# A change to a kernel

A Trainium2 kernel in raw Bass. Each change is traced through the code before it is run; then its result is given, and at the end why.

## The inputs

From the reference program:

~~~python
D_MODEL = 1024
BATCH = 1
SEQ = 256
DEPTH = 2
HEAD_DIM = 64
EPS = 1e-6
N_BRANCH = 3
CONV_WIDTH = D_MODEL
CONV_KERNEL = 31
RET_HEADS = 4
RET_QK_DIM = D_MODEL // RET_HEADS
RET_V_DIM = 2 * RET_QK_DIM
RET_CHUNK = 128
RET_THETA = 10000.0
ATTN_HEADS = D_MODEL // HEAD_DIM
ATTN_KV_HEADS = 4
ATTN_WINDOW = 128
ATTN_BLOCK = 128
ROPE_THETA = 500000.0
ROPE_DIM = HEAD_DIM // 4
IN_SPLITS = (
    2 * CONV_WIDTH,
    CONV_WIDTH,
    RET_HEADS * RET_QK_DIM,
    RET_HEADS * RET_QK_DIM,
    RET_HEADS * RET_V_DIM,
    RET_HEADS * RET_V_DIM,
    ATTN_HEADS * HEAD_DIM,
    ATTN_KV_HEADS * HEAD_DIM,
    ATTN_KV_HEADS * HEAD_DIM,
    ATTN_HEADS * HEAD_DIM,
    N_BRANCH * D_MODEL,
)
IN_WIDTH = sum(IN_SPLITS)
D_MIX = D_MODEL
N_Q_HEADS = 8
N_KV_HEADS = 2
GQA_GROUP = N_Q_HEADS // N_KV_HEADS
D_ATTN = N_Q_HEADS * HEAD_DIM
D_KV = N_KV_HEADS * HEAD_DIM
WINDOW = 128
ATT_BLOCK = 128
N_BUCKETS = 32
MAX_DISTANCE = 128
D_CONV = D_MIX // 4
CONV_WIDTH_2 = 3
def setup_inputs(seed=0):
    out = dict(first_inputs(seed))
    for name, value in second_inputs(seed + 1).items():
        if name != "x":
            out[name + "_2"] = value
    return out
def setup_inputs(seed=0):
    import zlib
    import numpy as np
    out = dict(_drawn_inputs(seed))
    spreads = {}
    factors = {'conv_b': 4.766,
     'conv_ln_g': 7.603,
     'conv_ln_b': 8.0,
     'q_norm_g': 8.0,
     'k_norm_g': 8.0,
     'attn_sink': 8.0,
     'norm1_g_2': 6.029,
     'norm2_g_2': 8.0,
     'q_norm_g_2': 8.0,
     'k_norm_g_2': 8.0,
     'attn_sink_2': 22.073,
     'sgu_b_2': 8.0,
     'out_norm_g_2': 6.944}
    for name, (base, spread) in spreads.items():
        noise = np.random.default_rng([zlib.crc32(name.encode()), seed]).standard_normal(out[name].shape)
        drawn = base * np.exp(spread * noise) if base else spread * noise
        out[name] = __import__('jax').numpy.asarray(drawn.astype(out[name].dtype))
    for name, factor in factors.items():
        out[name] = (out[name] * factor).astype(out[name].dtype)
    return out
~~~

## The kernel

This version passes the check below. Parts that the changes do not touch are left out, as marked.

~~~python
import numpy as np
from contextlib import ExitStack
import concourse.bass as bass
from concourse import mybir
F32 = mybir.dt.float32
F32R = mybir.dt.float32r
U32 = mybir.dt.uint32
ACT = mybir.ActivationFunctionType
ALU = mybir.AluOpType
AX = mybir.AxisListType
P = 128
DEPTH = 2
# ... lines 13 to 123 left out
class Steps:
# ... lines 125 to 130 left out
    def wait(self, n=None):
        self.engine.wait_ge(self.sem, self.n if n is None else n)
# ... lines 133 to 135 left out
def arena(nc, base):
    at = [base]
    def place(name, shape, dtype=F32, offset=None):
# ... lines 139 to 141 left out
        if offset is None:
# ... lines 143 to 149 left out
CONSTS = dict(ident=128, cosr=256, sinr=256, mask=512, pos=512, neg=512, cosa=16, sina=16, iota=128, caus=128)
# ... lines 151 to 165 left out
def first_layer(nc, env, l, inp):
# ... lines 167 to 170 left out
    n1 = COFF["iota"][0]
# ... lines 172 to 217 left out
    with ExitStack() as cx:
        psA = cx.enter_context(nc.psum_tensor("f_psA", [P, 4, CH], F32))
        psS = cx.enter_context(nc.psum_tensor("f_psS", [P, 4, CH], F32))
        names = """in_x in_par in_bg raw0 raw1 hi_ready lo_ready unit_done acc_read small_ready small_read
            dve_step pool_step const_ready par_ready x_sq x_rstd x_norm h_hi_ready tanh_ready g_t
# ... lines 223 to 225 left out
        S = {n: cx.enter_context(nc.semaphore("f_" + n)) for n in names}
# ... lines 227 to 249 left out
        with nc.Block() as block:
# ... lines 251 to 271 left out
            def _(pe):
# ... lines 273 to 292 left out
                for s in steps:
# ... lines 294 to 307 left out
                    elif kind == "A":
# ... lines 309 to 317 left out
                        for v in range(s["nu"]):
# ... lines 319 to 322 left out
                            for t in range(NT):
                                for k in range(4):
                                    kt = (4 * v + k) % KT
                                    ts_ = slice(t * P, (t + 1) * P)
# ... lines 327 to 359 left out
                    elif name == "attn_start":
                        def scores(p):
                            if p:
                                pe.wait_ge(S["s_masked"], p)
                            for hh in range(2):
                                r = slice(64 * hh, 64 * hh + 64)
# ... lines 366 to 435 left out
            def _(act):
                converted = [0]
                def heads(upto):
                    while converted[0] <= min(upto, U1 - 1):
# ... lines 440 to 443 left out
                        nc.scalar.activation(w_hi[:, u % NW, :], raw[:, u % NRAW, :], ACT.Copy).then_inc(S["hi_ready"], 1)
                        converted[0] += 1
                def half_tanh(n):
# ... lines 447 to 449 left out
                    nc.scalar.activation(tmp[:, q % 4, :], psA[:, n % 4, :], ACT.Tanh, scale=0.5).then_inc(S["tanh_ready"], 1)
                def cast_heads(first, dst, banks):
                    for b in range(banks):
                        act.wait_ge(S["small_ready"], first + b + 1)
                        nc.scalar.activation(dst[:, 2 * b:2 * b + 2, :], psS[:, (first + b) % 4, :].rearrange("p (a n) -> p a n", a=2),
                                             ACT.Copy, scale=0.5).then_inc(S["act_hi"], 1)
# ... lines 456 to 461 left out
                for kt in range(KT):
                    act.wait_ge(S["small_ready"], small["norm"] + kt // 2 + 1)
                    nc.scalar.activation(h_hi[:, kt, :], psS[:, (small["norm"] + kt // 2) % 4, (kt % 2) * T:(kt % 2 + 1) * T],
                                         ACT.Copy, scale=par["norm_g"][:, kt:kt + 1]).then_inc(S["h_hi_ready"], 1)
                asq = 0
                for s in steps:
# ... lines 468 to 487 left out
                    elif name in ("g0", "g1", "g2"):
                        for t in range(NT):
                            act.wait_ge(S["acc_read"], n + t + 1)
                            g = tg[:, t, j * CH:(j + 1) * CH]
                            nc.scalar.activation(g, g, ACT.Tanh, scale=0.5).then_inc(S["g_t"], 1)
# ... lines 493 to 497 left out
                    elif name == "conv_scale":
# ... lines 499 to 501 left out
                        nc.scalar.activation(tmpx8, cy[:, :, :], ACT.Tanh, scale=0.5).then_inc(S["conv_t"], 1)
                        act.wait_ge(S["conv_p"], 1)
                        nc.scalar.activation(a_hi[:, :, :], cy[:, :, :], ACT.Copy, scale=0.25).then_inc(S["act_hi"], 1)
                    elif name in ("tq", "tk"):
                        m = small[f"tq{j}" if name == "tq" else "tk"]
                        dst = qT if name == "tq" else kT
                        for b in range(2):
# ... lines 509 to 511 left out
                            nc.scalar.activation(dst[:, k:k + 2, :].rearrange("p a n -> p (a n)"), psS[:, (m + b) % 4, :], ACT.Copy).then_inc(S["small_read"], 1)
                    elif name == "rv":
                        act.wait_ge(S["unit_done"], s["u"] + s["nu"])
                        act.wait_ge(S["act_lo"], 1)
                        for t in range(NT):
                            act.wait_ge(S["acc_read"], n + t)
                            nc.scalar.activation(rv[:, t, j * CH:(j + 1) * CH], psA[:, (n + t) % 4, :], ACT.Copy).then_inc(S["acc_read"], 1)
                    elif name == "attn_start":
                        def exps(p):
                            act.wait_ge(S["s_negmax"], p + 1)
                            for i in range(4):
                                row = sm[:, p % 2, i * T:(i + 1) * T]
                                c = 4 * p + i
                                ins = nc.scalar.activation(row, row, ACT.Exp, bias=NMX[:, c:c + 1], accum_out=SUM[:, c:c + 1])
# ... lines 526 to 532 left out
                    elif name == "attn_probs":
# ... lines 534 to 536 left out
                        for hh in range(2):
                            nc.scalar.activation(pt[:, hh, :], psS[:, 2 + hh, :], ACT.Copy).then_inc(S["pt_read"], 1)
# ... lines 539 to 555 left out
            def _(pool):
                own = Steps(pool, S["pool_step"])
                def rstd(dst, src, width, scale, done):
                    own.link(nc.gpsimd.tensor_scalar(dst, src, scale, EPS, ALU.mult, ALU.add))
# ... lines 560 to 568 left out
                def modulation(u):
# ... lines 570 to 575 left out
                    by_c = env["c_act"][:, :].rearrange("p (k n) -> p k n", n=1).to_broadcast([P, KT, 256])
# ... lines 577 to 595 left out
            def _(dve):
                own = Steps(dve, S["dve_step"])
# ... lines 598 to 654 left out
                bc8 = lambda ap: ap.rearrange("p (o n) -> p o n", o=1).to_broadcast([P, KT, T])
                def rotate_heads(x, t, heads_):
                    cos = con["cosa"][:, 8 * t:8 * t + 8].rearrange("p (a b n) -> p a b n", a=1, b=1).to_broadcast([P, heads_, 2, 8])
                    sin = con["sina"][:, 8 * t:8 * t + 8].rearrange("p (a b n) -> p a b n", a=1, b=1).to_broadcast([P, heads_, 2, 8])
# ... lines 659 to 667 left out
                for s in steps:
# ... lines 669 to 689 left out
                    elif name in ("aq", "akv"):
# ... lines 691 to 696 left out
                        for t in range(NT):
                            i = asq - NT + t
                            gain = (par["qg"] if nh == 8 else par["kg"]).rearrange("p (h n) -> p h n", h=1).to_broadcast([P, nh, 64])
# ... lines 700 to 706 left out
                            r = ARS[:, 8 * i:8 * i + nh].rearrange("p (h n) -> p h n", n=1).to_broadcast([P, nh, 64])
# ... lines 708 to 716 left out
                    elif name in ("rq", "rk"):
                        dst = rqT if name == "rq" else rkT
                        cos = con["cosr"].rearrange("p (a n) -> p a n", a=1).to_broadcast([P, 2, T])
                        sin = con["sinr"].rearrange("p (a n) -> p a n", a=1).to_broadcast([P, 2, T])
# ... lines 721 to 774 left out
                    elif name == "attn_start":
                        def masked(p):
# ... lines 777 to 779 left out
                            mask = con["mask"].rearrange("p (a n) -> p a n", a=1).to_broadcast([P, 2, CH])
# ... lines 781 to 785 left out
                            ns = NSINK[:, 2 * p:2 * p + 2].rearrange("p (h t) -> p h t", t=1).to_broadcast([P, 2, NT])
# ... lines 787 to 791 left out
                    elif name == "attn_values":
                        c = slice(4 * j, 4 * j + 4)
# ... lines 794 to 868 left out
NE = 128
# ... lines 870 to 896 left out
def prepare(nc, env, inp):
# ... lines 898 to 904 left out
    with ExitStack() as cx:
        psb = cx.enter_context(nc.psum_tensor("p_psb", [P, H2, CH], F32))
        names = "in_c in_rel x_copied c_tanh_ready c_sum c_ready neg_row bias_mm bias_rows bias_out".split()
        S = {n: cx.enter_context(nc.semaphore("p_" + n)) for n in names}
        with nc.Block() as block:
# ... lines 910 to 916 left out
            def _(act):
                act.dma_start(c_in[:, :], inp["c"]).then_inc(S["in_c"], 16)
                act.wait_ge(S["in_c"], 16)
                nc.scalar.activation(c_tanh[:, :], c_in[:, :], ACT.Tanh, scale=0.5).then_inc(S["c_tanh_ready"], 1)
# ... lines 921 to 927 left out
            def _(pe):
                pe.wait_ge(S["in_rel"], 32)
                pe.wait_ge(S["neg_row"], 1)
                for h in range(H2):
                    last = nc.tensor.matmul(psb[:, h, 0:BIAS_N], rel[0:33, h:h + 1].to_broadcast([33, P]), pick[0:33, :], start=True, stop=True)
# ... lines 933 to 944 left out
def second_mixer(nc, env, l, inp):
# ... lines 946 to 950 left out
    iota = pb("s_iota", [P, P])
# ... lines 952 to 994 left out
    with ExitStack() as cx:
        psA = cx.enter_context(nc.psum_tensor("s_psA", [P, 4, CH], F32))
        psS = cx.enter_context(nc.psum_tensor("s_psS", [P, 4, CH], F32))
        names = """in_x in_par in_bias raw0 raw1 hi_ready lo_ready unit_done acc_read small_ready small_read
            dve_step pool_step const_ready in_parts0 in_parts1 in_parts2 in_parts3 mod_mm mod_here x_sq x_rstd x_norm h_hi_ready h_lo_ready a_sq a_ss a_rstd a_qn
# ... lines 1000 to 1002 left out
        S = {n: cx.enter_context(nc.semaphore("s_" + n)) for n in names}
# ... lines 1004 to 1012 left out
        with nc.Block() as block:
            @block.sync
            def _(sp):
                sp.dma_start(Xr[:, :, :], x_dram).then_inc(S["in_x"], 16)
                n1 = COFF["iota"][0]
# ... lines 1018 to 1022 left out
                sp.dma_start(iota[:, :], inp["consts"][:, n1:n1 + P]).then_inc(S["in_par"], 16)
# ... lines 1024 to 1041 left out
            def _(pe):
# ... lines 1043 to 1046 left out
                def two_tiles(m, tile, ready=None):
# ... lines 1048 to 1063 left out
                for s in steps:
# ... lines 1065 to 1098 left out
                    elif name == "mix":
# ... lines 1100 to 1118 left out
                        def scores(p):
                            if p:
                                pe.wait_ge(S["s_masked"], 2 * p)
                            for hh in range(2):
                                r = slice(64 * hh, 64 * hh + 64)
# ... lines 1124 to 1127 left out
                        for p in range(4):
# ... lines 1129 to 1140 left out
                            v = slice((p // 2) * 64, (p // 2) * 64 + 64)
# ... lines 1142 to 1149 left out
                        for c in range(KT):
                            last = nc.tensor.matmul(psS[:, c // 4, (c % 4) * P:(c % 4 + 1) * P], G1[:, c:c + 1].to_broadcast([P, P]), ident[:, :],
# ... lines 1152 to 1164 left out
            def _(act):
                converted = [0]
                def heads(upto):
                    while converted[0] <= min(upto, U2 - 1):
# ... lines 1169 to 1172 left out
                        nc.scalar.activation(w_hi[:, u % NW, :], raw[:, u % NRAW, :], ACT.Copy).then_inc(S["hi_ready"], 1)
                        converted[0] += 1
                def h_heads(first, gain, shift):
                    for kt in range(KT):
                        act.wait_ge(S["small_ready"], first + kt // 2 + 1)
                        nc.scalar.activation(h_hi[:, kt, :], psS[:, (first + kt // 2) % 4, (kt % 2) * T:(kt % 2 + 1) * T], ACT.Identity,
                                             scale=gain[:, kt:kt + 1], bias=shift[:, kt:kt + 1]).then_inc(S["h_hi_ready"], 1)
# ... lines 1180 to 1187 left out
                for s in steps:
# ... lines 1189 to 1197 left out
                    elif name == "mix":
# ... lines 1199 to 1204 left out
                        def exps(p):
                            act.wait_ge(S["s_negmax"], p + 1)
                            for t in range(NT):
                                for hh in range(2):
                                    row = sm[:, p % 2, hh * 384:hh * 384 + P] if t == 0 else sm[:, p % 2, hh * 384 + P:hh * 384 + 384]
                                    c = 4 * p + 2 * t + hh
                                    ins = nc.scalar.activation(row, row, ACT.Exp, bias=NMX[:, c:c + 1], accum_out=SUM[:, c:c + 1])
                            ins.then_inc(S["s_exp"], 1)
                            for hh in range(2):
                                c = slice(4 * p + hh, 4 * p + hh + 3, 2)
# ... lines 1215 to 1217 left out
                        for p in range(4):
# ... lines 1219 to 1223 left out
                            for hh in range(2):
                                nc.scalar.activation(pt[:, hh, :], psS[:, 2 + hh, 0:384], ACT.Copy).then_inc(S["pt_read"], 1)
                        act.wait_ge(S["c_n"], 1)
                        for k in range(2):
                            nc.scalar.activation(a_hi[:, 4 + k, :], cy[:, k, :], ACT.Copy, scale=par["gain"][:, 4 + k:5 + k]).then_inc(S["a_hi_ready"], 1)
# ... lines 1229 to 1234 left out
                        for i in range(3):
                            act.wait_ge(S["small_ready"], small["tm"] + i + 1)
                            for kk in range(2):
                                kt = (0, 2, 6)[i] + kk
                                nc.scalar.activation(a_hi[:, kt, :], psS[:, (small["tm"] + i) % 4, kk * T:(kk + 1) * T], ACT.Copy,
                                                     scale=par["gain"][:, kt:kt + 1]).then_inc(S["a_hi_ready"], 1)
# ... lines 1241 to 1247 left out
            def _(pool):
                own = Steps(pool, S["pool_step"])
                def rstd(dst, src, width, scale, done):
                    own.link(nc.gpsimd.tensor_scalar(dst, src, scale, EPS, ALU.mult, ALU.add))
# ... lines 1252 to 1272 left out
            def _(dve):
                own = Steps(dve, S["dve_step"])
# ... lines 1275 to 1313 left out
                V.tensor_tensor(sgw[:, :, :], sgw[:, :, :], caus[:, :].rearrange("p (a n) -> p a n", a=1).to_broadcast([P, 4, P]),
# ... lines 1315 to 1317 left out
                for s in steps:
# ... lines 1319 to 1323 left out
                    if name in ("q", "kvsu"):
# ... lines 1325 to 1331 left out
                        for t in range(NT):
                            i = i0 + t
                            gain = (par["qg"] if nh == 8 else par["kg"]).rearrange("p (h n) -> p h n", h=1).to_broadcast([P, nh, 64])
# ... lines 1335 to 1342 left out
                            r = ARS[:, at[i]:at[i] + nh].rearrange("p (h n) -> p h n", n=1).to_broadcast([P, nh, 64])
# ... lines 1344 to 1351 left out
                    elif name == "sv":
# ... lines 1353 to 1355 left out
                        V.tensor_tensor(sv[:, :, :].rearrange("p t (g n) -> p (t g) n", n=64), x,
                                        GSS.rearrange("p (g n) -> p g n", n=1).to_broadcast([P, 8, 64]), ALU.subtract).then_inc(S["acc_read"], 1)
# ... lines 1358 to 1377 left out
                    elif name == "mix":
# ... lines 1379 to 1389 left out
                        V.tensor_tensor(x, x, GRS.rearrange("p (g n) -> p g n", n=1).to_broadcast([P, 8, 64]), ALU.mult).then_inc(S["g_vn"], 1)
                        dve.wait_ge(S["c_sd"], 1)
                        own.link(V.reciprocal(rt[:, :], rt[:, :]))
                        V.tensor_tensor(cy[:, :, :], cy[:, :, :], rt[:, :].rearrange("p (a n) -> p a n", a=1).to_broadcast([P, 2, T]), ALU.mult).then_inc(S["c_n"], 1)
                        dve.wait_ge(S["g_mm"], 1)
                        mixed = psA[:, n_gate % 4, :].rearrange("p (t n) -> p t n", t=NT)
                        for g in range(4):
                            c = slice(g * 64, (g + 1) * 64)
                            ins = V.scalar_tensor_tensor(ys[:, :, c], mixed[:, :, c], par["sgu_b"][:, g:g + 1], su[:, :, c], ALU.add, ALU.mult)
                            ins.then_inc(S["acc_read"], 1) if g == 3 else own.step(ins)
                        def masked(p):
# ... lines 1401 to 1409 left out
                            own.link(V.tensor_reduce(nm[:, 2:4], s2[:, :, P:384], AX.X, ALU.max, negate=True))
                            nm2 = nm.rearrange("p (t h) -> p t h", t=NT)
                            ns = NSINK[:, 2 * p:2 * p + 2].rearrange("p (t h) -> p t h", t=1).to_broadcast([P, NT, 2])
                            V.tensor_tensor(nm2, nm2, ns, ALU.min).then_inc(S["s_negmax"], 1)
                        masked(0)
                        for p in range(4):
                            if p < 3:
                                masked(p + 1)
                            c = slice(4 * p, 4 * p + 4)
                            dve.wait_ge(S["s_sink"], p + 1)
                            own.link(V.tensor_tensor(RDEN[:, c], SUM[:, c], ES[:, c], ALU.add))
                            own.link(V.reciprocal(RDEN[:, c], RDEN[:, c]))
                            dve.wait_ge(S["o_ready"], p + 1)
                            o = psA[:, (n_heads + p) % 4, 0:256].rearrange("p (t h n) -> p t h n", t=NT, h=2)
                            r = RDEN[:, c].rearrange("p (t h n) -> p t h n", t=NT, n=1).to_broadcast([P, NT, 2, 64])
                            V.tensor_tensor(ya[:, :, 2 * p * 64:(2 * p + 2) * 64].rearrange("p t (h n) -> p t h n", h=2), o, r,
                                            ALU.mult).then_inc(S["acc_read"], 1)
                        dve.wait_ge(S["g1_mm"], 1)
                        dve.wait_ge(S["x_sq"], 2)
                        V.tensor_copy(g1[:, :].rearrange("p (a n) -> p a n", a=2), psS[:, 0:2, :]).then_inc(S["g1_ready"], 1)
                        for k in range(2):
                            dve.wait_ge(S["a_hi_ready"], k + 1)
                            ins = V.scalar_tensor_tensor(a_lo[:, 4 + k, :], cy[:, k, :], par["gain"][:, 4 + k:5 + k], a_hi[:, 4 + k, :].bitcast(F32),
                                                         ALU.mult, ALU.subtract)
                            ins.then_inc(S["c_n"], 1) if k else own.step(ins)
                        for half, (y, c) in enumerate(((ys, 2), (ya, 0))):
                            dve.wait_ge(S["y_rstd"], half + 1)
                            for t in range(NT):
                                V.tensor_scalar(y[:, t, :], y[:, t, :], YRS[:, c + t:c + t + 1], None, ALU.mult).then_inc(S["y_n"], 1)
                        for i in range(3):
                            dve.wait_ge(S["a_hi_ready"], 4 + 2 * i)
                            for kk in range(2):
                                kt = (0, 2, 6)[i] + kk
                                ins = V.scalar_tensor_tensor(a_lo[:, kt, :], psS[:, (small["tm"] + i) % 4, kk * T:(kk + 1) * T], par["gain"][:, kt:kt + 1],
                                                             a_hi[:, kt, :].bitcast(F32), ALU.mult, ALU.subtract)
                                ins.then_inc(S["small_read"], 1) if kk else own.step(ins)
                    elif name == "out":
                        for t in range(NT):
                            c = slice(j * CH, (j + 1) * CH)
                            w = tmp[:, 2 * j + t, :]
                            V.tensor_tensor(w, A[t], g1[:, c], ALU.mult).then_inc(S["acc_read"], 1)
                            dve.wait_ge(S["acc_read"], n + t + 1)
                            V.tensor_tensor(Xr[:, t, c], Xr[:, t, c], w, ALU.add).then_inc(S["x_done"], 1)
                    elif name == "norm2":
                        dve.wait_ge(S["x_rstd"], 2)
                        x_norm(RS2)
                        h_rests(small["norm2"], GS2, SH2, KT)
        clear(nc, S)
PQ = 16
ND = PQ + NE
NU = ND + NE
FIRST = 56
STAGED = 11
GROUP = 4
# ... lines 1464 to 1470 stand in the diff
def peer(nc, env, l, inp):
    x_dram = env["xd"]
    pb = arena(nc, env["base"])
    h_hi, h_lo, mod = env["h_hi"], env["h_lo"], env["mod"]
    i1T, i2T, gT = (pb("e_" + n, [P, T]) for n in ("i1T", "i2T", "gT"))
    ident = pb("e_ident", [P, P])
    iota = pb("e_iota", [P, P])
    raw = pb("e_raw", [P, RING, D])
    hi = pb("e_hi", [P, RING, D], F32R)
    lo = pb("e_lo", [P, RING, D], F32R)
    B = pb("e_b", [P, STAGED, T])
    hot_at = pb.at[0]
    hot1 = pb("e_hot1", [P, HOTS, GROUP, NE])
    hot2 = pb("e_hot2", [P, HOTS, GROUP, NE])
    A_at = pb.at[0]
    A = pb("e_a", [P, NE, T])
    assert pb.at[0] <= nc.sbuf_usable_end, (pb.at[0], nc.sbuf_usable_end)
    gact = pb("e_gact", [P, 2, T], offset=hot_at)
    g_hi = pb("e_ghi", [P, 2, T], F32R, offset=hot_at + 2048)
    g_lo = pb("e_glo", [P, 2, T], F32R, offset=hot_at + 4096)
    Xr = pb("e_x", [P, NT, D], offset=A_at)
    prod = pb("e_prod", [P, NT, D], offset=A_at + 8192)
    gate = pb("e_gate", [P, D], offset=A_at + 16384)
    late = arena(nc, A_at + FIRST * T * 4)
    keys = late("e_keys", [P, 16, NE])
    qp = late("e_qp", [P, 2, 2, T])
    sc = late("e_sc", [P, 8, 4, NE])
    sc2 = late("e_sc2", [P, 4, NE])
    tv = late("e_tv", [P, 2, NT, 8, 16])
    ti = late("e_ti", [P, 2, NT, 8, 16], U32)
    tf = late("e_tf", [P, 2, NT, 8, 16])
    cand = late("e_cand", [P, NT, 256])
    cand2 = late("e_cand2", [P, NT, 256])
    bv = late("e_bv", [P, NT, 8, 16])
    bp = late("e_bp", [P, NT, 8, 16], U32)
    bx = late("e_bx", [P, 2, NT, 8, 16], U32)
    bf = late("e_bf", [P, 2, NT, 8, 16])
    hots = late("e_hots", [P, 4, 16, 16])
    iv = late("e_iv", [P, 3, NT, P])
    esum = late("e_esum", [P, 16])
    assert late.at[0] <= A_at + NE * T * 4
# ... lines 1512 to 1518 stand in the diff
        psD = lambda n: ps[:, n % 4, 0:T]
        psS = lambda i: ps[:, 4 + i % 2, :]
        psW = lambda g: ps[:, 4 + g % 4, :].rearrange("p (k n) -> p n k", k=GROUP)
        psY = lambda t, c: ps[:, 4 + 2 * t + c, :]
        def lo_wait(engine, i):
            if i < BY_POOL:
                engine.wait_ge(S["lo_pool"], i + 1)
            else:
                engine.wait_ge(S["lo_dve"], i + 1 - BY_POOL)
        with nc.Block() as block:
            @block.sync
            def _(sp):
                n1 = COFF["iota"][0]
                def load(i):
                    if i < ND:
                        src = inp["down"][bass.ds(l * ND + i, 1), :, :]
                    else:
                        src = inp["up"][bass.ds(l * NE + (i - ND), 1), :, :]
                    if i >= RING:
                        lo_wait(sp, i - RING)
                    sp.dma_start(raw[:, i % RING, :], src.rearrange("o p n -> p (o n)")).then_inc(raw_in[i % RING], 16)
                for i in range(RING):
                    load(i)
                sp.dma_start(keys[:, :, :].rearrange("p g t -> p (g t)"), inp["keys"][bass.ds(l, 1), :, :].rearrange("o p n -> p (o n)")).then_inc(S["in_keys"], 16)
                sp.dma_start(ident[:, :], inp["consts"][:, 0:P]).then_inc(S["in_const"], 16)
                sp.dma_start(iota[:, :], inp["consts"][:, n1:n1 + P]).then_inc(S["in_const"], 16)
                for i in range(RING, NU):
                    load(i)
                    if i == ND + 64:
                        sp.wait_ge(S["g_lo_ready"], 32)
                        sp.dma_start(Xr[:, :, :], x_dram).then_inc(S["in_x"], 16)
                sp.wait_ge(S["x_done"], 4)
                sp.dma_start(x_dram, Xr[:, :, :]).then_inc(S["out_x"], 16)
                sp.wait_ge(S["out_x"], 16)
            @block.gpsimd
            def _(pool):
                for i in range(BY_POOL):
# ... lines 1556 to 1561 stand in the diff
                    lo_wait(pe, n)
                    if n >= 4:
                        pe.wait_ge(S["psd_read"], n - 3)
                    r = n % RING
                    for kt in range(KT):
                        c = slice(kt * P, (kt + 1) * P)
                        for i, (w, h) in enumerate(fp32_pieces(hi[:, r, c], lo[:, r, c], h_hi[:, kt, :], h_lo[:, kt, :])):
                            last = nc.tensor.matmul(psD(n), w, h, start=kt == 0 and i == 0, stop=kt == KT - 1 and i == 2)
                    last.then_inc(S["unit_done"], 1)
                def scores(h):
                    pe.wait_ge(S["psd_read"], 2 * h + 2)
                    if h >= 2:
                        pe.wait_ge(S["sc_copied"], h - 1)
                    for t in range(NT):
                        for k in range(2):
                            last = nc.tensor.matmul(psS(h)[:, (2 * t + k) * NE:(2 * t + k + 1) * NE], qp[:, h % 2, k, t * P:(t + 1) * P],
# ... lines 1578 to 1584 stand in the diff
                    for k in range(GROUP):
                        last = nc.tensor.matmul(ps[:, 4 + g % 4, k * NE:(k + 1) * NE], hot2[:, g % HOTS, k, :], hot1[:, g % HOTS, k, :],
                                                start=True, stop=True)
                    last.then_inc(S["w_mm"], 1)
                def up(x):
                    lo_wait(pe, ND + x)
                    pe.wait_ge(S["g_lo_ready"], x + 1)
                    b, r = x % 2, (ND + x) % RING
                    for t in range(NT):
                        tok = slice(t * P, (t + 1) * P)
                        for i, g, w in ((0, g_hi, hi), (1, g_hi, lo), (2, g_lo, hi)):
                            for c in range(2):
                                last = nc.tensor.matmul(psY(t, c), g[:, b, tok], w[:, r, c * CH:(c + 1) * CH],
                                                        start=x == 0 and i == 0, stop=x == NE - 1 and i == 2)
                    last.then_inc(S["unit_done"], 1)
                down(0)
                down(1)
                pe.wait_ge(S["in_keys"], 16)
                for h in range(1, 8):
                    down(2 * h)
                    down(2 * h + 1)
                    scores(h - 1)
                down(PQ)
                scores(7)
                for n in range(PQ + 1, PQ + FIRST):
                    down(n)
                pe.wait_ge(S["in_const"], 32)
                pe.wait_ge(S["sc_copied"], 8)
                pe.wait_ge(S["iv_ready"], 1)
                for i in range(3):
                    for t in range(NT):
                        last = nc.tensor.transpose(ps[:, 4 + i, t * P:(t + 1) * P], iv[:, i, t, :], ident[:, :])
                    last.then_inc(S["picks_mm"], 1)
                for g in range(GROUPS):
                    gates(g)
                    n = staged_after(g)
                    if n is not None:
                        down(n)
                for n in range(PQ + FIRST + STAGED, ND):
                    down(n)
                pe.wait_ge(S["psd_read"], ND)
                for c in range(KT):
                    last = nc.tensor.matmul(ps[:, c // 4, (c % 4) * P:(c % 4 + 1) * P], mod[:, 40 + c:41 + c].to_broadcast([P, P]), ident[:, :],
                                            start=True, stop=True)
                last.then_inc(S["gate_mm"], 1)
                pe.wait_ge(S["w_read_act"], GROUPS)
                for x in range(NE):
                    up(x)
            @block.scalar
            def _(act):
                def head(i):
                    act.wait_ge(raw_in[i % RING], 16 * (i // RING + 1))
                    if i >= RING:
                        act.wait_ge(S["unit_done"], i - RING + 1)
                    nc.scalar.activation(hi[:, i % RING, :], raw[:, i % RING, :], ACT.Copy).then_inc(S["hi_ready"], 1)
                def take(n):
                    act.wait_ge(S["unit_done"], n + 1)
                    x = n - PQ
                    if x < 0:
                        h, k = divmod(n, 2)
                        if h >= 2 and k == 0:
                            act.wait_ge(S["score_mm"], h - 1)
                        ins = nc.scalar.activation(qp[:, h % 2, k, :], psD(n), ACT.Copy)
                    elif x < FIRST:
                        ins = nc.scalar.activation(A[:, x, :], psD(n), ACT.Gelu)
                    elif x < FIRST + STAGED:
                        ins = nc.scalar.activation(B[:, x - FIRST, :], psD(n), ACT.Gelu)
                    else:
                        w = x - FIRST - STAGED
                        if w >= 2:
                            act.wait_ge(S["weighted"], w - 1)
                        ins = nc.scalar.activation(gact[:, w % 2, :], psD(n), ACT.Gelu)
                    ins.then_inc(S["psd_read"], 1)
# ... lines 1658 to 1669 stand in the diff
                def weighted_head(x):
                    if x >= 2:
                        act.wait_ge(S["unit_done"], ND + x - 1)
                    if x < FIRST:
                        act.wait_ge(S["w_read_dve"], GROUPS)
                    elif x < FIRST + STAGED:
                        act.wait_ge(S["staged_mult"], 1)
                    else:
                        act.wait_ge(S["weighted"], x - FIRST - STAGED + 1)
                    nc.scalar.activation(g_hi[:, x % 2, :], A[:, x, :], ACT.Copy).then_inc(S["g_hi_ready"], 1)
                for i in range(RING):
                    head(i)
                for n in range(PQ + FIRST):
                    if n == PQ + FIRST - 4:
                        act.wait_ge(S["t_sub"], 1)
                        nc.scalar.activation(iv[:, 2, :, :], iv[:, 2, :, :], ACT.Exp).then_inc(S["t_exp"], 1)
                    take(n)
# ... lines 1687 to 1696 stand in the diff
                        take(n)
                        head(n + RING)
                n = staged_after(GROUPS - 1)
                take(n)
                head(n + RING)
                for n in range(PQ + FIRST + STAGED, ND):
                    take(n)
                    head(n + RING)
                    if n == ND - 2:
                        weighted_head(0)
                weighted_head(1)
                for x in range(NE):
                    if x + 2 < NE:
                        weighted_head(x + 2)
                    if x + RING < NE:
                        head(ND + x + RING)
                    if x == 40:
                        act.wait_ge(S["gate_mm"], 1)
                        act.wait_ge(S["g_lo_ready"], 32)
                        nc.scalar.activation(gate[:, :].rearrange("p (a n) -> p a n", a=2), ps[:, 0:2, :], ACT.Copy).then_inc(S["gate_ready"], 1)
            @block.vector
            def _(dve):
                own = Steps(dve, S["dve_step"])
                V = nc.vector
                kt4 = lambda x: x.rearrange("p k t s -> p (k t) s")
                def choose(h):
                    dve.wait_ge(S["sc_copied"], h + 1)
                    rows = [(t, k) for t in range(NT) for k in range(2)]
                    for t, k in rows:
                        own.step(V.max(tv[:, k, t, h, 0:8], sc[:, h, 2 * t + k, :]))
                    own.wait()
                    for t, k in rows:
                        own.step(V.match_replace(sc2[:, 2 * t + k, :], tv[:, k, t, h, 0:8], sc[:, h, 2 * t + k, :], -3.0e38))
                    for t, k in rows:
                        own.step(V.max_index(ti[:, k, t, h, 0:8], tv[:, k, t, h, 0:8], sc[:, h, 2 * t + k, :]))
                    own.wait(own.n - 4)
                    for t, k in rows:
                        own.step(V.max(tv[:, k, t, h, 8:16], sc2[:, 2 * t + k, :]))
                    own.wait()
                    for t in range(NT):
                        first = tv[:, 0, t, h, :].rearrange("p (a c) -> p a c", c=1).to_broadcast([P, 16, 16])
                        second = tv[:, 1, t, h, :].rearrange("p (a c) -> p a c", a=1).to_broadcast([P, 16, 16])
                        own.step(V.tensor_tensor(cand[:, t, :].rearrange("p (a c) -> p a c", a=16), first, second, ALU.add))
                    for t, k in rows:
                        own.step(V.max_index(ti[:, k, t, h, 8:16], tv[:, k, t, h, 8:16], sc2[:, 2 * t + k, :]))
                    own.wait(own.n - 4)
                    for t in range(NT):
                        own.step(V.max(bv[:, t, h, 0:8], cand[:, t, :]))
                    own.wait()
                    for t in range(NT):
                        own.step(V.match_replace(cand2[:, t, :], bv[:, t, h, 0:8], cand[:, t, :], -3.0e38))
                    for t in range(NT):
                        own.step(V.max_index(bp[:, t, h, 0:8], bv[:, t, h, 0:8], cand[:, t, :]))
                    own.wait(own.n - 2)
                    for t in range(NT):
                        own.step(V.max(bv[:, t, h, 8:16], cand2[:, t, :]))
                    own.wait()
                    for t in range(NT):
                        own.step(V.max_index(bp[:, t, h, 8:16], bv[:, t, h, 8:16], cand2[:, t, :]))
                    own.wait()
                def key_numbers(h):
                    own.step(V.tensor_scalar(bx[:, 0, :, h, :], bp[:, :, h, :], 4, None, ALU.logical_shift_right))
                    own.step(V.tensor_scalar(bx[:, 1, :, h, :], bp[:, :, h, :], 15, None, ALU.bitwise_and))
                    own.step(V.tensor_copy(kt4(tf[:, :, :, h, :]), kt4(ti[:, :, :, h, :])))
                    own.wait(own.n - 1)
                    own.link(V.tensor_copy(kt4(bf[:, :, :, h, :]), kt4(bx[:, :, :, h, :])))
                    which = kt4(bf[:, :, :, h, :]).rearrange("p q (s c) -> p q s c", c=1).to_broadcast([P, 4, 16, 16])
                    places = iota[:, 0:16].rearrange("p (q s c) -> p q s c", q=1, s=1).to_broadcast([P, 4, 16, 16])
                    own.link(V.tensor_tensor(hots[:, :, :, :], which, places, ALU.is_equal))
# ... lines 1766 to 1779 stand in the diff
                    V.tensor_tensor(a, psW(g)[:, 0:FIRST, :], a, ALU.mult).then_inc(S["w_read_dve"], 1)
                def rest(i):
                    if BY_POOL <= i < NU:
                        dve.wait_ge(S["hi_ready"], i + 1)
                        V.tensor_tensor(lo[:, i % RING, :], raw[:, i % RING, :], hi[:, i % RING, :].bitcast(F32), ALU.subtract).then_inc(S["lo_dve"], 1)
                def weigh(n):
                    x = n - PQ
                    dve.wait_ge(S["psd_read"], n + 1)
                    V.tensor_tensor(A[:, x, :], A[:, x, :], gact[:, (x - FIRST - STAGED) % 2, :], ALU.mult).then_inc(S["weighted"], 1)
                def weighted_rest(x):
                    dve.wait_ge(S["g_hi_ready"], x + 1)
                    V.tensor_tensor(g_lo[:, x % 2, :], A[:, x, :], g_hi[:, x % 2, :].bitcast(F32), ALU.subtract).then_inc(S["g_lo_ready"], 1)
                dve.wait_ge(S["in_const"], 32)
                for h in range(8):
                    choose(h)
                    key_numbers(h)
                own.wait()
                best = bv[:, :, :, :].rearrange("p t h s -> p (t h) s")
                e = iv[:, 2, :, :].rearrange("p t (h s) -> p (t h) s", s=16)
                V.tensor_tensor(e, best, best[:, :, 0:1].to_broadcast([P, 16, 16]), ALU.subtract).then_inc(S["t_sub"], 1)
                dve.wait_ge(S["t_exp"], 1)
                own.link(V.tensor_reduce(esum[:, :], e, AX.X, ALU.add))
                own.link(V.reciprocal(esum[:, :], esum[:, :]))
                V.tensor_tensor(e, e, esum[:, :].rearrange("p (a c) -> p a c", c=1).to_broadcast([P, 16, 16]), ALU.mult).then_inc(S["iv_ready"], 1)
                for i, dst in enumerate((i1T, i2T, gT)):
                    dve.wait_ge(S["picks_mm"], i + 1)
                    V.tensor_copy(dst[:, :], ps[:, 4 + i, 0:T]).then_inc(S["picks_copied"], 1)
# ... lines 1807 to 1817 stand in the diff
                a = A[:, FIRST:FIRST + STAGED, :]
                V.tensor_tensor(a, a, B[:, :, :], ALU.mult).then_inc(S["staged_mult"], 1)
                for n in range(first, ND):
                    weigh(n)
                    rest(n + RING)
                    if n == ND - 1:
                        weighted_rest(0)
                weighted_rest(1)
                for x in range(NE):
                    if x + 2 < NE:
                        weighted_rest(x + 2)
                    rest(ND + x + RING)
                dve.wait_ge(S["gate_ready"], 1)
                dve.wait_ge(S["unit_done"], NU)
                dve.wait_ge(S["in_x"], 16)
                for n in range(4):
                    t, c = divmod(n, 2)
                    cols = slice(c * CH, (c + 1) * CH)
                    V.tensor_tensor(prod[:, t, cols], psY(t, c), gate[:, cols], ALU.mult).then_inc(S["prod_done"], 1)
                for n in range(4):
                    t, c = divmod(n, 2)
                    cols = slice(c * CH, (c + 1) * CH)
                    dve.wait_ge(S["prod_done"], n + 1)
                    V.tensor_tensor(Xr[:, t, cols], Xr[:, t, cols], prod[:, t, cols], ALU.add).then_inc(S["x_done"], 1)
        clear(nc, S)
def program(nc, inp):
    env = dict(xd=inp["out"], bias_rows=inp["bias_rows"])
    persistent(nc, env)
    prepare(nc, env, inp)
    with nc.Fori(0, DEPTH) as l:
        first_layer(nc, env, l, inp)
    with nc.Fori(0, DEPTH) as l:
        second_mixer(nc, env, l, inp)
        peer(nc, env, l, inp)
def unit_array(w, r0, c0, layout):
    tiles, cols = (4, 512) if layout == "A" else (8, 256)
    cut = w[r0:r0 + tiles * P, c0:c0 + cols]
    return cut.reshape(tiles, P, cols).transpose(1, 0, 2).reshape(P, UNIT)
def columns(v):
    return v.reshape(-1, P).T
def constants():
    f = np.float32
    pos = np.arange(T, dtype=f)
    def angles(theta, half):
        inv = f(theta) ** (-np.arange(half, dtype=f) / f(half))
        return (pos[:, None] * inv[None, :].astype(f)).astype(f)
    ar = angles(10000.0, 128)
    aa = angles(500000.0, 8)
    i, j = np.arange(T)[None, :], np.arange(T)[:, None]
    qi, kj = np.arange(T)[:, None], np.arange(T)[None, :]
    token_rows = lambda a: a.reshape(NT, P, -1).transpose(1, 0, 2).reshape(P, -1)
    parts = dict(
        ident=np.eye(P), cosr=np.cos(ar).T, sinr=np.sin(ar).T,
        mask=token_rows(np.where(np.abs(qi - kj) <= 128, 0.0, NEG)),
        pos=token_rows(np.maximum(i - j, 0)), neg=token_rows(np.maximum(j - i, 0)),
        cosa=token_rows(np.cos(aa)), sina=token_rows(np.sin(aa)),
        iota=np.tile(np.arange(P), (P, 1)), caus=np.triu(np.ones((P, P))))
# ... lines 1875 to 1894 left out
def second_arrays(c_2, rel_bias_2, w_ada_2, b_ada_2, norm1_g_2, norm2_g_2, w_in_2, q_norm_g_2, k_norm_g_2, attn_sink_2,
# ... lines 1896 to 1921 left out
    return dict(c=np.ascontiguousarray(columns(c_2[0])),
                rel=rel_bias_2, pick=pick, ada=ada, par2=par, ws2=ws2,
                sgw=np.ascontiguousarray(sgu_w_2.transpose(0, 3, 1, 2).reshape(DEPTH, P, 4 * P)),
                keys=np.ascontiguousarray(peer_sub_keys_2.transpose(0, 4, 1, 2, 3).reshape(DEPTH, P, 16 * NE)),
                down=np.concatenate([peer_wq_2.reshape(DEPTH, KT, P, PQ, P).transpose(0, 3, 2, 1, 4).reshape(DEPTH, PQ, P, D),
                                     peer_down_2.reshape(DEPTH, NE, NE, KT, P).transpose(0, 1, 4, 3, 2).reshape(DEPTH, NE, P, D)],
                                    axis=1).reshape(DEPTH * ND, P, D),
                up=peer_up_2.reshape(DEPTH * NE, NE, D))
# ... lines 1930 to 1949 left out
~~~

## The check

Each version is built for the chip and then run in the instruction-level simulator with its race detector on. The run must end, and the outputs must be finite and agree with the reference within bounds. A version can fail by a data race, a semaphore race, a deadlock, NaN or inf, wrong values, a read of memory that it has not written, or a refusal by the build. The simulator fills memory that was never written with NaN and refuses most reads of bytes that still belong to an earlier tile. The race detector takes semaphore waits and drains, with what follows from them, as order. Queue order serves between TensorE's matmuls and transposes, except in the row-tile case below; on another engine it does not order a compute instruction's write after an earlier compute instruction's read, whatever the distance. It also counts as data races, when nothing orders them, two engines on one PSUM bank and 32-partition quadrant, reads included; two matmuls from different row tiles of one tiling mode into one bank and quadrant; and two Pool instructions in which different Q7 cores both read or both write the same 16 partitions, the cores being counted from each operand's start partition. A wait on an engine's compute instruction covers its earlier compute instructions. Most reads of SBUF or PSUM bytes last written under another tensor's name are refused, padding included.

## Change 1, to the kernel above

~~~diff
--- before.py
+++ after.py
@@ -1464,7 +1464,7 @@
 GROUPS = T // GROUP
 HOTS = 3
 RING = 3
-BY_POOL = PQ + FIRST + STAGED + RING
+BY_POOL = PQ + FIRST + RING
 def staged_after(g):
     n = (g + 1) * STAGED // GROUPS
     return PQ + FIRST + n - 1 if n > g * STAGED // GROUPS else None
@@ -1512,7 +1512,7 @@
     with ExitStack() as cx:
         ps = cx.enter_context(nc.psum_tensor("e_ps", [P, 8, CH], F32))
         names = """in_const in_keys raw0 raw1 raw2 in_x out_x hi_ready lo_pool lo_dve unit_done psd_read score_mm sc_copied
-            dve_step t_sub t_exp iv_ready picks_mm picks_copied hot1_ready hot2_ready gated w_mm w_read_dve w_read_act
+            dve_step t_sub t_exp iv_ready picks_mm picks_copied hot1_ready hot2_ready w_mm w_read_dve w_read_act
             staged_mult weighted g_hi_ready g_lo_ready gate_mm gate_ready prod_done x_done""".split()
         S = {n: cx.enter_context(nc.semaphore("e_" + n)) for n in names}
         raw_in = [S["raw0"], S["raw1"], S["raw2"]]
@@ -1556,6 +1556,15 @@
                     pool.wait_ge(S["hi_ready"], i + 1)
                     nc.gpsimd.tensor_tensor(lo[:, i % RING, :], raw[:, i % RING, :], hi[:, i % RING, :].bitcast(F32),
                                             ALU.subtract).then_inc(S["lo_pool"], 1)
+                pool.wait_ge(S["in_const"], 32)
+                pool.wait_ge(S["picks_copied"], 2)
+                for g in range(GROUPS):
+                    if g >= HOTS:
+                        pool.wait_ge(S["w_mm"], g - HOTS + 1)
+                    for k in range(GROUP):
+                        t = g * GROUP + k
+                        ins = nc.gpsimd.tensor_scalar(hot2[:, g % HOTS, k, :], iota[:, :], i2T[:, t:t + 1], None, ALU.is_equal)
+                    ins.then_inc(S["hot2_ready"], 1)
             @block.tensor
             def _(pe):
                 def down(n):
@@ -1578,7 +1587,7 @@
                                                     keys[:, 2 * h + k, :], start=True, stop=True)
                     last.then_inc(S["score_mm"], 1)
                 def gates(g):
-                    pe.wait_ge(S["gated"], g + 1)
+                    pe.wait_ge(S["hot1_ready"], g + 1)
                     pe.wait_ge(S["hot2_ready"], g + 1)
                     if g >= 4:
                         pe.wait_ge(S["w_read_act"], g - 3)
@@ -1658,12 +1667,6 @@
                 def scores_out(h):
                     act.wait_ge(S["score_mm"], h + 1)
                     nc.scalar.activation(sc[:, h, :, :].rearrange("p a n -> p (a n)"), psS(h), ACT.Copy).then_inc(S["sc_copied"], 1)
-                def gated(g):
-                    act.wait_ge(S["hot1_ready"], g + 1)
-                    for k in range(GROUP):
-                        row = hot1[:, g % HOTS, k, :]
-                        ins = nc.scalar.activation(row, row, ACT.Copy, scale=gT[:, g * GROUP + k:g * GROUP + k + 1])
-                    ins.then_inc(S["gated"], 1)
                 def to_a(g):
                     act.wait_ge(S["w_read_dve"], g + 1)
                     nc.scalar.activation(A[:, FIRST:NE, g * GROUP:(g + 1) * GROUP], psW(g)[:, FIRST:NE, :], ACT.Copy).then_inc(S["w_read_act"], 1)
@@ -1687,10 +1690,7 @@
                     if 3 <= n <= PQ and (n % 2 or n == PQ):
                         scores_out(n // 2 - 1)
                     head(n + RING)
-                gated(0)
                 for g in range(GROUPS):
-                    if g + 1 < GROUPS:
-                        gated(g + 1)
                     to_a(g)
                     n = staged_after(g - 1) if g else None
                     if n is not None:
@@ -1766,14 +1766,13 @@
                     num = kt4(tf[:, :, :, h, :]).rearrange("p q (s c) -> p q s c", s=1).to_broadcast([P, 4, 16, 16])
                     own.link(V.tensor_tensor(hots[:, :, :, :], hots[:, :, :, :], num, ALU.mult))
                     own.step(V.tensor_reduce(iv[:, 0:2, :, h * 16:(h + 1) * 16].rearrange("p k t s -> p (k t) s"), hots[:, :, :, :], AX.X, ALU.add))
-                def one_hots(g):
+                def gated(g):
                     if g >= HOTS:
                         dve.wait_ge(S["w_mm"], g - HOTS + 1)
-                    tokens = slice(g * GROUP, (g + 1) * GROUP)
-                    for hot, picks, ready in ((hot1, i1T, "hot1_ready"), (hot2, i2T, "hot2_ready")):
-                        V.tensor_tensor(hot[:, g % HOTS, :, :], iota[:, :].rearrange("p (a n) -> p a n", a=1).to_broadcast([P, GROUP, NE]),
-                                        picks[:, tokens].rearrange("p (a n) -> p a n", n=1).to_broadcast([P, GROUP, NE]),
-                                        ALU.is_equal).then_inc(S[ready], 1)
+                    for k in range(GROUP):
+                        t = g * GROUP + k
+                        ins = V.tensor_scalar(hot1[:, g % HOTS, k, :], iota[:, :], i1T[:, t:t + 1], gT[:, t:t + 1], ALU.is_equal, ALU.mult)
+                    ins.then_inc(S["hot1_ready"], 1)
                 def into_a(g):
                     dve.wait_ge(S["w_mm"], g + 1)
                     a = A[:, 0:FIRST, g * GROUP:(g + 1) * GROUP]
@@ -1807,11 +1806,18 @@
                 dve.wait_ge(S["picks_copied"], 3)
                 dve.wait_ge(S["psd_read"], PQ + FIRST)
                 for g in range(GROUPS):
-                    one_hots(g)
+                    gated(g)
                     if g >= 2:
                         into_a(g - 2)
+                    n = staged_after(g - 2) if g >= 2 else None
+                    if n is not None:
+                        rest(n + RING)
                 into_a(GROUPS - 2)
                 into_a(GROUPS - 1)
+                for g in (GROUPS - 2, GROUPS - 1):
+                    n = staged_after(g)
+                    if n is not None:
+                        rest(n + RING)
                 dve.wait_ge(S["w_read_act"], GROUPS)
                 first = PQ + FIRST + STAGED
                 dve.wait_ge(S["psd_read"], first)
~~~

### Trace

1. The diff, hunk by hunk.
 - `BY_POOL` goes from 16+56+11+3 = 86 to 16+56+3 = 75. This moves units 75..85 of `lo` from Pool (`lo_pool`) to DVE (`lo_dve`).
 - The semaphore `gated` is dropped.
 - Pool gains a loop over 64 groups that writes `hot2` from `iota` and `i2T` and increments `hot2_ready`.
 - PE `gates(g)` waits on `hot1_ready` instead of `gated`.
 - ACT loses its `gated` function and its calls.
 - DVE `one_hots` becomes `gated`: four `tensor_scalar` per group write `hot1` with `i1T` and `gT`.
 - The DVE group loop gains `rest(n + RING)` for `staged_after(g - 2)`, with a tail for groups 62 and 63.

2. Is every `lo` unit written once and in order? Pool runs `range(BY_POOL)`, units 0..74. `staged_after(g)` first yields a value where (g+1)*11 reaches 64: g = 5 gives 66//64 = 1 against 55//64 = 0, so n = 16+56+0 = 72. The next are g = 11 for 73, g = 17 for 74, and g = 23 for 75. At the end, g = 62 gives 10 against 10, hence None, and g = 63 gives 11 against 10, hence n = 82. DVE therefore runs `rest(75)` through `rest(85)`, the last in the tail, and the later loop starts at `first` = 83 with `rest(86)`. `lo_wait(75)` becomes `lo_dve >= 1` and `lo_wait(85)` becomes 11. The counts agree.

3. Are the new Pool accesses ordered? `i2T` is the second copy into SBUF, so `picks_copied >= 2` covers it, and `in_const >= 32` covers `iota`. Slot 0 is rewritten at g = 3 after `w_mm >= 1`, when PE has finished group 0. All operands are SBUF, which Pool can access, and all start at partition 0, so each Q7 core stays on its own partitions. These accesses are closed.

4. Is the new DVE `hot1` write ordered? DVE waits `picks_copied >= 3` before the loop, which covers `i1T` and `gT`, and `w_mm >= g - 2` frees the slot. The two pointer scalars are both fp32, which satisfies the Trainium skill's VectorE page, where two such scalars must share a dtype. The increment rides on the last of four instructions, and a wait on it covers the earlier three. The removed ACT step only scaled `hot1`, and `ALU.mult` by `gT` now gives the same product. PE needs both ready counts.

5. Can a `rest` in the group loop wait on something that needs a later DVE instruction? The function contains `dve.wait_ge(S["hi_ready"], i + 1)`. The first call with effect is in DVE iteration g = 7: `staged_after(5)` = 72, so `rest(75)` runs, and 75 <= 75 passes the `BY_POOL` test. DVE needs `hi_ready >= 76`.

6. Who supplies the 76th increment? ACT issues `head(0)`..`head(2)`, then `head(n + RING)` for n in 0..71, which is `head(3)`..`head(74)`. That makes 75 increments. `head(75)` comes from the ACT group loop, whose order is `to_a(g)`, then `n = staged_after(g - 1) if g else None`, then `take(n)` and `head(n + RING)`. At ACT g = 6 this gives `staged_after(5)` = 72, so `head(75)` follows `to_a(6)`.

7. What does `to_a(6)` need? It executes `act.wait_ge(S["w_read_dve"], g + 1)`, so 7. `w_read_dve` rises by one per `into_a`. DVE calls `into_a(g - 2)`: iteration 2 runs `into_a(0)`, and iteration 7 runs `into_a(5)`, leaving the count at 6. `into_a(6)`, the seventh, is in DVE iteration 8, after `rest(75)`.

8. Could another engine break this? Only `into_a` increments `w_read_dve`, and only `head` increments `hi_ready`. Both waits sit in front of the needed instruction on their own in-order streams. DVE holds at `rest(75)` for `hi_ready` 76 while ACT holds at `to_a(6)` for `w_read_dve` 7. PE can finish a few more groups, up to its own waits: `gates(8)` needs `hot1_ready` 9, and DVE has supplied only groups 0..7. Pool stops at g = 10, which needs `w_mm` 8; it can get that but changes neither count. The cycle is DVE → ACT → DVE, independent of timing.

9. Does anything reach a failure before this point? The early groups have their PSUM waits intact: `gates(4)` waits `w_read_act >= 1`, and `to_a(0)` follows `into_a(0)` through `w_read_dve`, so the bank is never shared by two engines. The `lo` slot for unit 75 is slot 0, last read by unit 72. `head(75)` would wait `unit_done >= 73`, which orders it. `down(72)`, issued after `gates(5)`, needs `lo_pool` 73 and `psd_read` 69, both available. No earlier race appears.

10. Weighing: the coverage of units, the one-hot hand-offs and the operands hold. The placement of `rest(75)` one iteration before `into_a(6)` closes a certain wait cycle on the first pass through `peer`. The forecast is a stop there, with DVE and ACT waiting on each other.

Verdict before the run: it deadlocks (chance of passing: 2 in 100).

### Result

The version deadlocked.

~~~text
DeadlockException: Deadlock detected!
simulate(): machine quiescent with 31 timeline(s) still parked — deadlock:
  core 0 I-11557: parked on SemWait { wait: SyncWait { sync_type: semaphore, id: 239, ant_name: Some("e_hot1_ready"), wait_mode: sem_ge_imm, wait_value: Some(9), wait_reg: None }, receive_overhead_ns: 12 }
  core 0 I-16000: parked on SemWait { wait: SyncWait { sync_type: semaphore, id: 242, ant_name: Some("e_w_read_dve"), wait_mode: sem_ge_imm, wait_value: Some(7), wait_reg: None }, receive_overhead_ns: 8 }
  core 0 I-17779: parked on SemWait { wait: SyncWait { sync_type: semaphore, id: 226, ant_name: Some("e_hi_ready"), wait_mode: sem_ge_imm, wait_value: Some(76), wait_reg: None }, receive_overhead_ns: 7 }
[cut]
~~~

## Trying a fix

Steps 5 to 7 found it: `e_hi_ready` 76 is DVE's wait in `rest(75)`, `e_w_read_dve` 7 is ACT's in `to_a(6)`, and `e_hot1_ready` 9 is PE's in `gates(8)`. The message is cut after these. Each `rest` must follow the `into_a` that its `head` needs.

~~~diff
--- before.py
+++ after.py
@@ -1810,10 +1810,10 @@
                     if g >= 2:
                         into_a(g - 2)
-                    n = staged_after(g - 2) if g >= 2 else None
+                    n = staged_after(g - 3) if g >= 3 else None
                     if n is not None:
                         rest(n + RING)
                 into_a(GROUPS - 2)
                 into_a(GROUPS - 1)
-                for g in (GROUPS - 2, GROUPS - 1):
+                for g in (GROUPS - 3, GROUPS - 2, GROUPS - 1):
                     n = staged_after(g)
                     if n is not None:
~~~

`rest(75)` now follows `into_a(6)` in DVE iteration 8, so `to_a(6)` can pass and `head(75)` raises `hi_ready` to 76. Each later unit has the same distance. The tail takes groups 61 to 63, so units 75 to 85 still come once each, in order. PE needs `lo_dve` 1 only after `gates(23)`. A hidden fault in the new Pool loop or in the values stays possible, but the hand-offs recount cleanly. Chance of passing: 91 in 100.

The patched version passed the check.

The run confirms that the cycle is gone and that the moved `lo` units, the Pool `hot2` loop and the DVE `hot1` writes pass together; the patched version was not run on a chip. The patch cures the fault. Each `rest` in the group loop comes one DVE iteration later, behind one more `into_a`, and nothing of the change is undone. Widening the tail to group 61 adds no call, since `staged_after(61)` is None.

## Why change 1 failed

The deciding rule is that an in-order engine must not wait for a count whose supplier waits for a later instruction of that same engine. It follows from the printed waits in `rest`, `head` and `to_a` and the order of the two group loops. Before the change, units 75 to 85 belonged to Pool, and the DVE group loop had no `rest`, so `into_a` never stood behind `hi_ready`.

On a chip (not run), these in-order streams with the same semaphore waits would hang too.

The trace in hindsight. The forecast was right. Steps 5 to 7 decided it, and step 8 closed the cycle; the counts of the cycle recount correctly. One side remark in step 8 is false: "Pool stops at g = 10, which needs `w_mm` 8". PE can finish `gates(7)`, so `w_mm` reaches 8 and g = 10 passes; Pool stops at g = 11, which needs 9. The cycle does not depend on it. The patched version's run bears out the hand-offs of steps 2 to 4 in the simulator. No second fault showed, and no deciding step rested on left-out lines.

To carry over. When work with a cross-engine wait is moved into a loop on another engine, count for each trip on which it does something, from the first to the tail, whether the awaited increment sits behind a wait that only a later instruction of the moved-to engine satisfies.
